# A change to a kernel

A Trainium2 kernel in raw Bass. Each change is traced through the code before it is run; then its result is given, and at the end why.

## The inputs

From the reference program:

~~~python
D_MODEL = 1024
BATCH = 1
SEQ = 512
DEPTH = 2
N_MIXERS = 2
N_DIFF_LAYERS = (DEPTH + 1) // 2
N_SWA_LAYERS = DEPTH // 2
DIFF_HEADS = 8
DIFF_HEAD_DIM = D_MODEL // DIFF_HEADS // 2
DIFF_Q_BLOCK = 128
SWA_Q_HEADS = 16
SWA_KV_HEADS = 4
SWA_GROUP = SWA_Q_HEADS // SWA_KV_HEADS
SWA_HEAD_DIM = D_MODEL // SWA_Q_HEADS
WINDOW = 128
SWA_BLOCK = WINDOW
ROPE_DIM = 64
ROPE_THETA = 10000.0
D_FF = 2816
CONV_WIDTH = 3
PLE_DIM = 256
EPS = 1e-6
DEPTH_2 = 1
CONV_CH = D_MODEL // 2
CONV_WIDTH_2 = 31
N_HEADS = 8
HEAD_DIM = 64
ATTN_WIDTH = N_HEADS * HEAD_DIM
D_FF_2 = ((8 * D_MODEL // 3 + 255) // 256) * 256
Q_BLOCK = 128
COL_SIZES = (2 * CONV_CH,
             ATTN_WIDTH,
             ATTN_WIDTH,
             ATTN_WIDTH,
             N_HEADS,
             D_MODEL,
             D_MODEL)
IN_COLS = sum(COL_SIZES)
COL_SPLITS = tuple(int(s) for s in np.cumsum(COL_SIZES)[:-1])
_drawn_inputs = setup_inputs
def setup_inputs(seed=0):
    out = dict(first_inputs(seed))
    for name, value in second_inputs(seed + 1).items():
        if name != "x":
            out[name + "_2"] = value
    return out
def setup_inputs(seed=0):
    import zlib
    import numpy as np
    out = dict(_drawn_inputs(seed))
    spreads = {}
    factors = {'ple_norm': 5.292,
     'swa_sinks': 8.0,
     'ffn_conv_b': 3.106,
     'g_mix_2': 5.589,
     'b_dw_2': 4.161,
     'g_conv_ln_2': 22.287,
     'b_conv_ln_2': 23.206,
     'g_q_2': 8.0,
     'g_k_2': 8.0,
     'g_ffn_2': 10.949}
    for name, (base, spread) in spreads.items():
        noise = np.random.default_rng([zlib.crc32(name.encode()), seed]).standard_normal(out[name].shape)
        drawn = base * np.exp(spread * noise) if base else spread * noise
        out[name] = __import__('jax').numpy.asarray(drawn.astype(out[name].dtype))
    for name, factor in factors.items():
        out[name] = (out[name] * factor).astype(out[name].dtype)
    return out
~~~

## The kernel

This version passes the check below. Parts that the changes do not touch are left out, as marked.

~~~python
from contextlib import ExitStack
import numpy as np
import concourse.bass as bass
from concourse import mybir
ALU = mybir.AluOpType
ACT = mybir.ActivationFunctionType
F32 = mybir.dt.float32
F32R = mybir.dt.float32r
I32 = mybir.dt.int32
AX = mybir.AxisListType.X
P = 128
T = 512
TB = T // P
# ... lines 14 to 19 left out
RAWS = 2
BANKS = 7
EPS = 1e-6
TAPS = 31
CONV = 512
CT = CONV // P
PADW = T + TAPS - 1
# ... lines 27 to 64 left out
for _name, _n in (("attn_norm", 16), ("ffn_norm", 16), ("ple_norm", 16), ("final_norm", 8),
                  ("g_mix", 8), ("g_ffn", 8), ("subln", 1), ("conv_w", 2 * 4 * 2 * FC),
                  ("sinks", 16), ("b_forget", 1), ("w_dw", TAPS * CT), ("b_dw", CT),
                  ("g_ln", CT), ("b_ln", CT), ("g_q", 1), ("g_k", 1), ("w_f", KC * 8)):
# ... lines 69 to 73 left out
for _name, _n in (("ident", P), ("before", P), ("after", P), ("ones", 1), ("heads", 2),
# ... lines 75 to 78 left out
def constants():
# ... lines 80 to 86 left out
    put("ones", 1)
# ... lines 88 to 98 left out
class Own:
    def __init__(self, eng, sem):
        self.eng, self.sem, self.n = eng, sem, 0
    def step(self, ins):
        ins.then_inc(self.sem, 1)
# ... lines 104 to 122 left out
    bank = banks[j % len(banks)]
    earlier = sum(banks[t % len(banks)] == bank for t in range(j))
    return bank, BEFORE[stage][bank] + earlier + i
def build(nc, xT, pT, posd, wts, par, con, lamd, outT):
    ctx = ExitStack()
    with ctx:
# ... lines 129 to 135 left out
        X = sb("X", [P, KC, T])
# ... lines 137 to 142 left out
        R = sb("R", [P, T])
# ... lines 144 to 147 left out
        AR = sb("AR", [P, 9344])
# ... lines 149 to 172 left out
        PS = ctx.enter_context(nc.psum_tensor("PS", [P, 8, T], F32))
# ... lines 174 to 194 left out
        one = ccon("ones")
        ones = one.broadcast_to((P, P))
# ... lines 197 to 205 left out
        apad = AR[:, 5120:5120 + CT * PADW].rearrange("p (c t) -> p c t", c=CT)
        cvo = ar(7296, 4)
# ... lines 208 to 243 left out
        asig_ready, a_ready, taps_done = sem("asig_ready"), sem("a_ready"), sem("taps_done")
# ... lines 245 to 253 left out
        dve_tap = [sem(f"dve_tap{c}") for c in range(CT)]
# ... lines 255 to 267 left out
        def padded(stage, B, src, t):
# ... lines 269 to 271 left out
            s = src.rearrange("p (n two c) -> p n two c", two=2, c=64)
# ... lines 273 to 352 left out
        def _(pool):
            with pool.Fori(0, SLABS // 4) as i:
                for j in range(4):
                    pool.wait_ge(hi_ready, 4 * i + j + 1)
                    for c in (slice(0, D // 2), slice(D // 2, D)):
                        ins = pool.tensor_tensor(wlo[:, j, c], raw[:, j % RAWS, c],
                                                 f32(whi[:, j, c]), ALU.subtract)
                    ins.then_inc(lo_ready, 1)
        @block.tensor
        def _(pe):
            def mm(out, w, x, start, stop):
                return pe.matmul(out, w, x, start=start, stop=stop)
            def mm3(out, ahi, alo, bhi, blo, start, stop):
                mm(out, ahi, bhi, start, False)
                mm(out, ahi, blo, False, False)
                return mm(out, alo, bhi, False, stop)
# ... lines 369 to 386 left out
            def norm_sum(norm):
                pe.wait_ge(sq_used, KC * (NORMS.index(norm) + 1))
                src, c = (R, TB) if norm == "mix" else (acc, 0)
                for t in range(TB):
                    last = mm(PS[:, 7, c + t:c + t + 1], src[:, t * P:t * P + P], one, True, True)
                last.then_inc(ss_done, 1)
            def spread_norm(norm):
                pe.wait_ge(rcol_ready, NORMS.index(norm) + 1)
                src = {"mix": mixc[:, 0:TB], "final": mixc[:, TB:2 * TB]}.get(norm, rcol)
                if norm == "final":
                    pe.wait_ge(r_ready, NORMS.index("final") + 1)
                for t in range(TB):
                    last = mm(PS[:, 7, t * P:t * P + P], src[:, t:t + 1].broadcast_to((P, P)), ident,
# ... lines 400 to 489 left out
            def scores(kind, g):
# ... lines 491 to 522 left out
                for s, out in enumerate(outs):
                    rows = slice(64 * s, 64 * s + 64)
                    if kind == 3:
                        h = 2 * j + s
                        mm(out, minusR[rows, h:h + 1].broadcast_to((64, P)), cc[rows, keys], False, False)
                for u in range(2):
                    for s, out in enumerate(outs):
# ... lines 530 to 534 left out
                        last = mm(blocks, con[rows, 0, :], con[rows, c:c + len(masks), :], False, u == 1)
# ... lines 536 to 578 left out
            def output_squares(h):
# ... lines 580 to 582 left out
                last = mm(PS[0:8, 6, :], ccon("pick", 7 - h, 15 - h), sq[:, h % 2, :],
                          h in (0, OFIRST), False)
                if h in (OFIRST - 1, 7):
                    pe.wait_ge(epsq_ready, 1 if h < OFIRST else 2)
                    rows = epsq[:, :].rearrange("p (h q) -> p h q", q=4)
                    for q in range(4):
                        last = mm(PS[0:8, 6, q * P:q * P + P], rows[:, :, q], ident, False, q == 3)
                last.then_inc(osum_done, 1)
            def spread_factor(h):
# ... lines 592 to 595 left out
                mm(PS[:, spread_bank(h), :], con_sb[0:8, row:row + 1].broadcast_to((8, P)),
# ... lines 597 to 629 left out
            def head_sums(t):
                bank, _ = tile_of(*qk3(t))
                pe.wait_ge(hsq_ready, t + 1)
                for b in range(TB):
                    last = mm(PS[:, bank, 2 * b:2 * b + 2], sq[:, t % 2, b * P:b * P + P], ccon("heads"),
                              True, True)
                last.then_inc(hsum_done, 1)
            def head_spread(t):
                bank, _ = tile_of(*qk3(t))
                pe.wait_ge(hinv_ready, t + 1)
                for b in range(TB):
                    for s in range(2):
                        one_head = hinv[:, t % 2, 2 * b + s:2 * b + s + 1].broadcast_to((P, 64))
                        last = mm(PS[64 * s:64 * s + 64, bank, b * P:b * P + P], one_head, ident, True, True)
                last.then_inc(hspread, 1)
            def feed_forward(l):
                norm = f"ffn{l}"
                hi, lo, ready = split_of(norm)
                ab = ABUF[l]
                for p, n in enumerate(PARTS):
                    tiles(f"up{l}.{p}", 2 * n, hi, lo, KC, ready if p == 0 else None,
                          norm if p == 0 else None)
                    tiles(f"down{l}.{p}", KC, chunks(Bhi[ab]), chunks(Blo[ab]), n,
                          (act_split, l * FC + PART0[p]))
            def embedding(l):
                stage = f"pp{l}"
                pe.wait_ge(p_split, 2 * l + 2)
                for q in range(2):
                    s, slot, _ = slab_of(stage, 0, q)
                    weights(s)
                    for m in range(4):
                        out = open_tile(stage, 0, 4 * q + m)
                        for k in range(2):
                            c = (2 * m + k) * P
                            last = mm3(out, whi[:, slot, c:c + P], wlo[:, slot, c:c + P],
                                       qkhi[:, 0, k, :], qklo[:, 0, k, :], k == 0, k == 1)
                    last.then_inc(slab_done, 1)
                hi, lo, ready = split_of(f"ple{l}")
                tiles(f"gate{l}", KC, hi, lo, KC, ready, f"ple{l}")
            first_pair("qk1a", "attn0")
            pe.wait_ge(consts_ready, 3)
            values("v1", "attn0", 4, T, (0,))
            norm_sum("attn0")
            values("v1", "attn0", 4, T, (1,), halfway=lambda: spread_norm("attn0"))
            values("v1", "attn0", 4, T, (2, 3))
            scores(1, 0)
            values("v1", "attn0", 4, T, range(4), half=1)
            attention(1, "attn0", ((0, 0, 1), (1, 0, 2)))
            output_squares(7)
            tiles("o1", KC, chunks(Bhi[0]), chunks(Blo[0]), KC, (o_split, 0), lead=3,
                  late=8 - OFIRST, meanwhile=lambda: [spread_factor(h) for h in range(OFIRST, 8)])
            feed_forward(0)
            embedding(0)
            first_pair("kq2a", "attn1", lambda: values("v2", "attn1", 2, 256, (0,), tell=False))
            norm_sum("attn1")
            values("v2", "attn1", 2, 256, (1,), halfway=lambda: spread_norm("attn1"))
            project_qk("kq2", "attn1", 0)
            attention(2, "attn1", ((1, 0, 1),))
            tiles("o2", KC, chunks(Bhi[0]), chunks(Blo[0]), KC, (o_split, 8))
            feed_forward(1)
            embedding(1)
            hi, lo, ready = split_of("final")
            tiles("a3", 4, hi, lo, KC, ready, lead=3)
            def mix_sums():
                norm_sum("final")
                norm_sum("mix")
            tile("a3", 0, 4, hi, lo, KC, halfway=mix_sums)
            tile("a3", 0, 5, hi, lo, KC, halfway=lambda: spread_norm("mix"))
            pe.wait_ge(p_split, 5)
            pe.wait_ge(tile_free[6], 3)
            for k in range(KC):
                last = mm3(PS[0:8, 6, :], wfhi[:, 8 * k:8 * k + 8], wflo[:, 8 * k:8 * k + 8],
                           hi[:, k, :], lo[:, k, :], k == 0, k == KC - 1)
                if k == KC // 2 - 1:
                    spread_norm("final")
            last.then_inc(f_done, 1)
            for t in range(6, 8):
                tile("a3", 0, t, hi, lo, KC)
            for t in range(2):
                project_qk("qk3a", "final", t)
            values("v3", "final", 4, T, (0,))
            head_sums(0)
            head_sums(1)
            values("v3", "final", 4, T, (1,))
            head_spread(0)
            head_spread(1)
            values("v3", "final", 4, T, (2, 3))
            project_qk("qk3", "final", 0)
            attention(3, "final", ((1, 0, 2), (1, 1, 2)))
            tiles("gb3", 8, hi, lo, KC, None)
            def mean():
                for c in range(CT):
                    pe.wait_ge(taps_done, c + 1)
                    last = mm(PS[:, 5, :], ones, cvo[:, c, :], c == 0, c == CT - 1)
                last.then_inc(mean_done, 1)
            def variance():
                for c in range(CT):
                    pe.wait_ge(csq_ready, c + 1)
                    last = mm(PS[:, 6, :], ones, sq[:, c % 2, :], c == 0, c == CT - 1)
                    last.then_inc(var_done, 1)
            def two_tiles(stage, s, slot, first, xhi, xlo):
                weights(s)
                for m in range(2):
                    out = open_tile(stage, 0, first + m)
                    for k in range(4):
                        c = (4 * m + k) * P
                        last = mm3(out, whi[:, slot, c:c + P], wlo[:, slot, c:c + P],
                                   xhi(k), xlo(k), k == 0, k == 3)
                last.then_inc(slab_done, 1)
            pe.wait_ge(o_split, 20)
            for q in range(4):
                s, slot, _ = slab_of("ao3", 0, q)
                two_tiles("ao3", s, slot, 2 * q, lambda k: pthi[:, k, :], lambda k: ptlo[:, k, :])
            for what, n in JOIN:
                s, slot, _ = slab_of("gc3", 0, JOIN_SLAB[what, n])
                first = JOIN_TILE[what, n]
                if what == "gate":
                    weights(s)
                    out = open_tile("gc3", 0, first)
                    for k in range(KC):
                        c = slice(k * P, k * P + P)
                        last = mm3(out, whi[:, slot, c], wlo[:, slot, c], hi[:, k, :], lo[:, k, :],
                                   k == 0, k == KC - 1)
                    last.then_inc(slab_done, 1)
                else:
                    if n == 0:
                        pe.wait_ge(c_split, CT)
                    two_tiles("gc3", s, slot, first, lambda k: qkhi[:, k // 2, k % 2, :],
                              lambda k: qklo[:, k // 2, k % 2, :])
                if (what, n) == ("gate", 1):
                    mean()
                if (what, n) == ("gate", 3):
                    variance()
            tiles("out3", 8, chunks(Bhi[1]), chunks(Blo[1]), KC, (c_split, CT))
            feed_forward(2)
        @block.scalar
        def _(act):
            own = Own(act, act_step)
            def high(s, slot, half):
                act.wait_ge(raw_ready[slot % RAWS], 16 * half + 16)
                act.activation(whi[:, slot, :], raw[:, slot % RAWS, :], ACT.Copy)\
                   .then_inc(hi_ready, 1)
            def used(stage, i, j, more=True):
                s, slot, half = slab_of(stage, i, j)
                act.wait_ge(slab_done, s + 1)
                if more:
                    high(s + RING, slot, half + RING // RAWS)
            def freed(stage, i, j):
                bank, before = tile_of(stage, i, j)
                act.wait_ge(tile_free[bank], before + 2)
            def square_and_high(norm, m, slot):
                n = NORMS.index(norm)
                c = KC * n + m
                if norm in GAIN:
                    name, col = GAIN[norm]
                    act.activation(chunks(Bhi[BUF[norm]])[:, m, :], X[:, m, :], ACT.Copy,
                                   scale=gain(name, col, m)).then_inc(xhi_ready, 1)
                if not (n == 0 and m < 2):
                    act.wait_ge(sq_used, c - 1)
                act.activation(sq[:, slot, :], X[:, m, :], ACT.Square).then_inc(sq_ready, 1)
            def root(norm):
                n = NORMS.index(norm)
                act.wait_ge(ss_done, n + 1)
                act.activation(rootc[:, :], PS[:, 7, 0:TB], ACT.Sqrt, scale=1.0 / D, bias=eps[:, 0:1])\
                   .then_inc(root_ready, 1)
            def rounds(n, body):
                if n == 1:
                    body(0)
                elif n == 2:
                    body(0)
                    body(1)
                else:
                    with act.Fori(0, n) as i:
                        body(i)
            def residual(stage, norm, last=False):
                if norm:
                    act.wait_ge(r_ready, NORMS.index(norm))
# ... lines 807 to 813 left out
            def values(stage, halves, slabs, width):
                for hf in halves:
# ... lines 816 to 824 left out
                    for t in range(TB):
# ... lines 826 to 831 left out
                        for out, src in outs:
                            col = (mixc if stage == "v3" else rcol)[:, t:t + 1]
                            last = act.activation(out, src, ACT.Copy, scale=col)
# ... lines 835 to 933 left out
            def output_high(src, c):
                hi = pthi[:, c, :] if src is OA3 else chunks(Bhi[0])[:, c, :]
                act.wait_ge(o_ready, (OP0[3] if src is OA3 else OP0[2]) + c + 1)
                act.activation(hi, src[:, c, :], ACT.Copy).then_inc(ohi_ready, 1)
            def feed_forward(l, last=False):
                root(f"ffn{l}")
                n0 = l * FC
                for p, n in enumerate(PARTS):
                    stage = f"up{l}.{p}"
                    def body(i):
                        for pair in range(2):
# ... lines 945 to 953 left out
                            if l < 2:
                                act.wait_ge(conv_done, 2 * (n0 + q) + 1)
                                src = cv
                            else:
                                freed(stage, i, 2 * pair)
                                src = us
                            act.activation(us[:, 2 * pair, :] if l < 2 else cv[:, 2 * pair, :],
                                           src[:, 2 * pair, :], ACT.Silu).then_inc(silu_ready, 1)
# ... lines 962 to 1097 left out
            for r in (0, 64):
                ins = act.activation(cc[r:r + 8, :], frow[:, 0, :], ACT.Copy)
            ins.then_inc(cchi_ready, 1)
# ... lines 1101 to 1118 left out
            def join_conv(q):
                used("gc3", 0, JOIN_SLAB["conv", q])
                for m in (2 * q, 2 * q + 1):
                    act.wait_ge(a_ready, CT + m + 1)
# ... lines 1123 to 1126 left out
            for c in range(CT):
# ... lines 1128 to 1130 left out
                act.activation(sq[:, c % 2, :], cvo[:, c, :], ACT.Square).then_inc(csq_ready, 1)
            for m in (2, 3):
                used("gc3", 0, JOIN_SLAB["gate", m])
            act.wait_ge(var_done, CT)
            act.activation(sinT[:, :], PS[:, 6, :], ACT.Sqrt, scale=1.0 / CONV, bias=eps[:, 0:1])\
# ... lines 1136 to 1140 left out
            for c in range(CT):
                act.wait_ge(cn_ready, c + 1)
                own.step(act.activation(cvo[:, c, :], cvo[:, c, :], ACT.Silu,
                                        scale=cpar("g_ln", c), bias=cpar("b_ln", c)))
            own.wait()
            for c in range(CT):
                act.activation(qkhi[:, c // 2, c % 2, :], cvo[:, c, :], ACT.Copy)\
# ... lines 1148 to 1160 left out
        def _(dve):
            own = Own(dve, dve_step)
            tt, stt, ts = dve.tensor_tensor, dve.scalar_tensor_tensor, dve.tensor_scalar
# ... lines 1164 to 1168 left out
            def low(norm, m):
                if norm in GAIN:
# ... lines 1171 to 1174 left out
                    stt(chunks(Blo[b])[:, m, :], X[:, m, :], gain(name, col, m),
                        f32(chunks(Bhi[b])[:, m, :]), ALU.mult, ALU.subtract).then_inc(x_split, 1)
            def add_square(norm, m, slot):
                c = KC * NORMS.index(norm) + m
                dve.wait_ge(sq_ready, c + 1)
                tt(acc[:, :], acc[:, :], sq[:, slot, :], ALU.add).then_inc(sq_used, 1)
# ... lines 1181 to 1200 left out
            def residual(stage, norm):
                if norm:
                    clear_sum()
                def body(i):
                    for j in range(4):
# ... lines 1206 to 1208 left out
                        tt(X[:, m, :], X[:, m, :], PS[:, bank, :], ALU.add)\
# ... lines 1210 to 1213 left out
            def values_low(stage, halves, width):
                n0 = {"v1": 0, "v2": 2 * TB, "v3": 3 * TB}[stage]
                for hf in halves:
                    for t in range(TB):
# ... lines 1218 to 1227 left out
                        for q, (out, src, hi) in enumerate(parts):
                            col = (mixc if stage == "v3" else rcol)[:, t:t + 1]
                            ins = stt(out, src, col, f32(hi), ALU.mult, ALU.subtract)
                            if q == 0 and len(parts) == 2:
                                own.step(ins)
                        ins.then_inc(tile_free[bank], 1)
# ... lines 1234 to 1239 left out
            def rope(stage, t, n):
# ... lines 1241 to 1250 left out
                tt(qraw[:, b, :], qraw[:, b, :], swap[:, b, :], ALU.add).then_inc(rope_ready, 1)
            def q_low(n, b, which):
                dve.wait_ge(qhi_ready, n + 1)
                stt(qklo[:, b, which, :], qraw[:, n % 2, :], (QSCALE, 1.0)[which],
                    f32(qkhi[:, b, which, :]), ALU.mult, ALU.subtract).then_inc(q_ready, 1)
            def maxima(kind, g):
                nb = band(kind, g % 4)[1]
                for s in range(2):
                    n = SC0[kind] + 2 * g + s
                    dve.wait_ge(score_done, n + 1)
                    src, c = PS[:, score_bank(kind, n), 0:nb * P], n % 4
                    if kind == 2:
                        own.step(dve.tensor_reduce(nmax[:, 4 + c:5 + c], src, AX, ALU.max,
                                                   negate=True))
                    else:
                        dve.tensor_reduce(nmax[:, c:c + 1], src, AX, ALU.max, negate=True)\
# ... lines 1267 to 1277 left out
            def normalise(kind, g):
# ... lines 1279 to 1282 left out
                if kind == 2:
                    dve.wait_ge(sink_ready, g + 1)
                    own.step(tt(rsum[:, c:c + 2], rsum[:, c:c + 2], rsum[:, 4 + c:6 + c], ALU.add))
                    own.wait()
                if kind == 1:
                    own.step(dve.reciprocal(rinv[:, c + 1:c + 2], rsum[:, c + 1:c + 2]))
                    own.wait()
                    own.step(stt(rinv[:, c:c + 1], sum1[:, g:g + 1], lam[:, 5:6], rinv[:, c + 1:c + 2],
                                 ALU.mult, ALU.mult))
                    own.wait()
                    stt(pr[:, b + 1, :], pr[:, b + 1, :], rinv[:, c:c + 1], pr[:, b, :],
                        ALU.mult, ALU.add).then_inc(prob_ready, 1)
# ... lines 1295 to 1311 left out
            def normed_low(h):
                dve.wait_ge(ohi_ready, h + 1)
                stt(chunks(Blo[0])[:, h, :], OA[:, h, :], gs[:, 0:1], f32(chunks(Bhi[0])[:, h, :]),
# ... lines 1315 to 1318 left out
            def square_sums(a, b):
                stt(epsq[:, a:b], sum1[:, a:b], P * EPS, sum1[:, a:b], ALU.mult, ALU.mult)\
                    .then_inc(epsq_ready, 1)
            def output_low(src, c):
                hi, lo = ((pthi[:, c, :], ptlo[:, c, :]) if src is OA3 else
                          (chunks(Bhi[0])[:, c, :], chunks(Blo[0])[:, c, :]))
                dve.wait_ge(ohi_ready, OP0[3 if src is OA3 else 2] + c + 1)
                tt(lo, src[:, c, :], f32(hi), ALU.subtract).then_inc(o_split, 1)
# ... lines 1327 to 1368 left out
            def feed_forward(l):
                factor(f"ffn{l}")
                n0 = l * FC
                for p, n in enumerate(PARTS):
                    stage = f"up{l}.{p}"
                    def body(i):
                        for pair in range(2):
# ... lines 1376 to 1379 left out
                            if l < 2:
                                for u in range(2):
                                    c, x = cv[:, 2 * pair + u, :], us[:, 2 * pair + u, :]
                                    dve.wait_ge(mid_ready, 2 * (n0 + q) + u + 1)
                                    own.step(stt(c[:, 1:T], x[:, 0:T - 1], conv_w[:, l, 0, u, bass.ds(q, 1)],
                                                 c[:, 1:T], ALU.mult, ALU.add))
                                    own.wait()
                                    stt(c[:, 0:T - 1], x[:, 1:T], conv_w[:, l, 2, u, bass.ds(q, 1)],
                                        c[:, 0:T - 1], ALU.mult, ALU.add).then_inc(conv_done, 1)
# ... lines 1389 to 1412 left out
            def embedding(l, nxt):
                factor(f"ple{l}")
                clear_sum()
                for m in range(KC + 2):
# ... lines 1417 to 1419 left out
                    if 1 <= m <= KC:
# ... lines 1421 to 1424 left out
                        tt(X[:, c, :], X[:, c, :], PS[:, 7, :], ALU.add).then_inc(ple_added, 1)
# ... lines 1426 to 1457 left out
            own.step(ts(A[:, 3, :], A[:, 1, :], 1.0 / (2 * np.pi), MAGIC, ALU.mult, ALU.add))
# ... lines 1459 to 1464 left out
            for c in (c1, c2, c3):
                own.step(stt(A[:, 1, :], A[:, 3, :], -c, A[:, 1, :], ALU.mult, ALU.add))
# ... lines 1467 to 1474 left out
            own.step(ts(A[:, 2, :], A[:, 2, :], -1.0, np.pi / 2, ALU.mult, ALU.add))
# ... lines 1476 to 1480 left out
            dve.tensor_reduce(lam[:, 0:2], M, AX, ALU.add).then_inc(consts_ready, 1)
            factor("attn0")
            dve.wait_ge(trig_ready, 3)
            own.step(tt(lam[:, 4:5], lam[:, 3:4], lam[:, 2:3], ALU.subtract))
            own.wait()
            own.step(ts(lam[:, 5:6], lam[:, 4:5], -LAM_INIT, None, ALU.add))
            own.step(ts(gs[:, 0:1], cpar("subln"), 1.0 - LAM_INIT, None, ALU.mult))
            own.step(ts(gs[:, 1:2], cpar("g_q"), QSCALE, None, ALU.mult))
            own.step(dve.tensor_copy(gs[:, 2:3], cpar("g_k")))
            own.step(ts(sinT[:, :], sinT[:, :], ccon("sign"), None, ALU.mult))
            own.wait()
            def rope_tables():
                own.step(tt(rC, cosT[:, :], R[:, :], ALU.mult))
                own.step(tt(rS, sinT[:, :], R[:, :], ALU.mult))
                own.wait()
            rope_tables()
            for t in range(2):
                rope("qk1a", t, t)
            for t in range(2):
                q_low(t, 0, t)
            values_low("v1", (0,), T)
            maxima(1, 0)
            normalise(1, 0)
            values_low("v1", (1,), T)
            rope("qk1", 0, 2)
            q_low(*place_of(1, 0))
            attention(1)
            square_sums(4 * OFIRST, 32)
            invert_output_root(True)
            for h in (6, 7):
                norm_output(h)
            for h in (6, 7):
                normed_low(h)
            residual("o1", "ffn0")
            feed_forward(0)
            embedding(0, "attn1")
            zero_padding("v2")
            factor("attn1")
            rope_tables()
            for t in range(2):
                rope("kq2a", t, QT0[2] + t)
            for t in range(2):
                q_low(QT0[2] + t, 0, 1 - t)
            values_low("v2", (0,), 256)
            maxima(2, 0)
            rope("kq2", 0, QT0[2] + 2)
            attention(2)
            output_low(OA, 7)
            residual("o2", "ffn1")
            feed_forward(1)
            embedding(1, "final")
            own.step(dve.memset(apad[:, :, 0:TAPS - 1], 0.0))
            dve.wait_ge(phi_ready, 5)
            tt(wflo[:, :], cpar("w_f", 0, KC * 8), f32(wfhi[:, :]), ALU.subtract).then_inc(p_split, 1)
            own.step(dve.memset(R[:, :], 0.0))
            own.wait()
            for m in range(KC):
                c = KC * NORMS.index("mix") + m
                dve.wait_ge(sq_ready, c + 1)
                tt(R[:, :], R[:, :], sq[:, m % 2, :], ALU.add).then_inc(sq_used, 1)
                dve.wait_ge(sq_used, c + 1)
            def mix_factors():
                dve.wait_ge(ss_done, NORMS.index("mix") + 1)
                own.step(ts(mixc[:, 0:TB], PS[:, 7, TB:2 * TB], 1.0 / D, None, ALU.mult))
                own.step(ts(mixc[:, TB:2 * TB], PS[:, 7, 0:TB], 1.0 / D, EPS, ALU.mult, ALU.add))
                own.wait()
                stt(mixc[:, 0:TB], mixc[:, TB:2 * TB], EPS, mixc[:, 0:TB], ALU.mult, ALU.add)\
                    .then_inc(mixc_ready, 1)
                dve.wait_ge(root_ready, NORMS.index("mix") + 1)
                dve.reciprocal(mixc[:, :], mixc[:, :]).then_inc(rcol_ready, 2)
                dve.wait_ge(rspread, NORMS.index("mix"))
                dve.tensor_copy(R[:, :], PS[:, 7, :]).then_inc(r_ready, 1)
                dve.wait_ge(r_ready, NORMS.index("mix"))
            mix_factors()
            def final_norm():
                dve.wait_ge(rspread, NORMS.index("mix") + 1)
                for m in range(KC):
                    ins = stt(X[:, m, :], X[:, m, :], cpar("final_norm", m), PS[:, 7, :], ALU.mult, ALU.mult)
                ins.then_inc(r_ready, 1)
            queue = [(c + u, w) for c in (0, 2) for w in range(TAPS) for u in range(2)]
# ... lines 1561 to 1573 stand in the diff
                        ins.then_inc(dve_tap[c], 1)
            def gate_a(q):
                b = 3 * (q % 2)
                dve.wait_ge(asig_ready, q + 1)
                bank, before = tile_of("a3", 0, 2 * q)
                dve.wait_ge(tile_free[bank], before + 2)
                tt(apad[:, q, TAPS - 1:], atmp[:, b, :], atmp[:, b + 2, :], ALU.mult)\
                    .then_inc(a_ready, 1)
            for q in range(4):
                if q >= 2:
                    dve.wait_ge(a_ready, q - 1)
                for u in (1, 0) if q < 3 else (0, 1):
                    done("a3", 0, 2 * q + u)
                    scaled(atmp[:, 3 * (q % 2) + u, :], "a3", 0, 2 * q + u)
                if q:
                    gate_a(q - 1)
            gate_a(3)
            dve.wait_ge(a_ready, 4)
            def head_scaled(t):
                done(*qk3(t))
                bank, _ = tile_of(*qk3(t))
                if t >= 2:
                    dve.wait_ge(q_ready, QT0[3] + t - 1)
                tt(qraw3[:, t % 2, :], PS[:, bank, :], R[:, :], ALU.mult).then_inc(rope_ready, 1)
            dve.wait_ge(f_done, 1)
            own.step(tt(frow[:, 0, :], PS[0:8, 6, :], R[0:8, :], ALU.mult))
            own.wait()
            own.step(ts(frow[:, 0, :], frow[:, 0, :], cpar("b_forget")[0:8], None, ALU.add))
            own.wait()
            ts(frow[:, 2, :], frow[:, 0, :], 0.0, None, ALU.min).then_inc(f_lin, 1)
            dve.wait_ge(f_lin, 1)
            final_norm()
            zero_padding("v3")
            taps(4)
            head_scaled(0)
            dve.wait_ge(f_exp, 1)
            own.step(tt(frow[:, 2, :], frow[:, 2, :], frow[:, 1, :], ALU.subtract))
            own.wait()
            own.step(dve.memset(frow[:, 1, :], 1.0))
            own.wait()
            dve.tensor_tensor_scan(frow[:, 0, :], frow[:, 1, :], frow[:, 2, :], 0.0, ALU.mult, ALU.add)\
                .then_inc(cum_ready, 1)
            dve.wait_ge(cum_ready, 1)
            def head_inverse(t):
                dve.wait_ge(hroot_ready, t + 1)
                dve.reciprocal(hinv[:, t % 2, :], hinv[:, t % 2, :]).then_inc(hinv_ready, 1)
            def head_norm(t):
                bank, _ = tile_of(*qk3(t))
                dve.wait_ge(hspread, t + 1)
                dve.wait_ge(rope_ready, QT0[3] + t + 1)
                tt(qraw3[:, t % 2, :], qraw3[:, t % 2, :], PS[:, bank, :], ALU.mult)\
                    .then_inc(tile_free[bank], 1)
            def head_low(t):
                _, b, u = place_of(3, t)
                dve.wait_ge(qhi_ready, QT0[3] + t + 1)
                stt(qklo[:, b, u, :], qraw3[:, u, :], gs[:, 1 + u:2 + u], f32(qkhi[:, b, u, :]),
                    ALU.mult, ALU.subtract).then_inc(q_ready, 1)
            head_scaled(1)
            taps(6)
            for t in range(2):
                head_inverse(t)
            taps(6)
            for t in range(2):
                head_norm(t)
            dve.wait_ge(cchi_ready, 1)
            for r in (32, 96):
                ins = tt(cc[r:r + 8, :], frow[:, 0, :], f32(cc[0:8, :]), ALU.subtract)
            ins.then_inc(cc_ready, 1)
            for t in range(2):
                head_low(t)
            taps(10)
            values_low("v3", (0,), T)
            head_scaled(2)
            head_inverse(2)
            attention(3)
            for c in range(4):
                output_low(OA3, c)
            dve.wait_ge(o_split, 20)
            for m in range(8):
                done("gb3", 0, m)
                if m >= 2:
                    dve.wait_ge(sig_ready, 2 * KC + m - 1)
                scaled(t3[:, m % 2, :], "gb3", 0, m)
                taps(TAPS_A_TILE)
            dve.wait_ge(sig_ready, 3 * KC)
            def gate_attention(q):
                done("ao3", 0, q)
                for m in (2 * q, 2 * q + 1):
                    bank, _ = tile_of("ao3", 0, m)
                    tt(G[:, m, :], G[:, m, :], PS[:, bank, :], ALU.mult).then_inc(tile_free[bank], 1)
            for q in range(4):
                gate_attention(q)
                taps(-(-len(queue) // (4 - q)))
            def join_scaled(m):
                done("gc3", 0, JOIN_SLAB["gate", m])
                if m >= 6:
                    dve.wait_ge(a_ready, CT + m - 5)
                scaled(t6[:, m % 6, :], "gc3", 0, JOIN_TILE["gate", m])
            def join_conv(q):
                done("gc3", 0, JOIN_SLAB["conv", q])
                for u in range(2):
                    m = 2 * q + u
                    dve.wait_ge(sig_ready, 3 * KC + m + 1)
                    bank, before = tile_of("gc3", 0, JOIN_TILE["conv", q] + u)
                    t = t6[:, m % 6, :]
                    tt(t, t, PS[:, bank, :], ALU.mult).then_inc(tile_free[bank], 1)
                    dve.wait_ge(tile_free[bank], before + 2)
                    tt(G[:, m, :], G[:, m, :], t, ALU.add).then_inc(a_ready, 1)
                for u in range(2):
                    m = 2 * q + u
                    dve.wait_ge(chi_ready, CT + m + 1)
                    tt(chunks(Blo[1])[:, m, :], G[:, m, :], f32(chunks(Bhi[1])[:, m, :]), ALU.subtract)\
                        .then_inc(c_split, 1)
            dve.wait_ge(taps_done, CT)
            for m in range(2):
                join_scaled(m)
            dve.wait_ge(mean_done, 1)
            for c in range(CT):
                stt(cvo[:, c, :], PS[:, 5, :], -1.0 / CONV, cvo[:, c, :], ALU.mult, ALU.add)\
                    .then_inc(cen_ready, 1)
            for m in (2, 3):
                join_scaled(m)
            dve.wait_ge(croot_ready, 1)
            own.step(dve.reciprocal(cosT[:, :], sinT[:, :]))
            own.wait()
            dve.wait_ge(cen_ready, CT)
            for c in range(CT):
                tt(cvo[:, c, :], cvo[:, c, :], cosT[:, :], ALU.mult).then_inc(cn_ready, 1)
            join_scaled(4)
            for c in range(CT):
                dve.wait_ge(chi_ready, c + 1)
                tt(qklo[:, c // 2, c % 2, :], cvo[:, c, :], f32(qkhi[:, c // 2, c % 2, :]),
                   ALU.subtract).then_inc(c_split, 1)
            join_scaled(5)
            own.wait()
            for what, n in JOIN[6:]:
                if what == "gate":
                    join_scaled(n)
                else:
                    join_conv(n)
            residual("out3", "ffn2")
            feed_forward(2)
def slabs_of(inputs):
    out = np.empty((SLABS, P, D), np.float32)
    at = [0]
    def put(a):
        out[at[0]] = a.reshape(P, -1)
        at[0] += 1
    def tiles(w, cols, nk=KC, rows=None):
        w = w[:, cols] if rows is None else w[rows][:, cols]
        w = w.reshape(nk, P, P).transpose(1, 0, 2)
        s = np.zeros((P, KC, P), np.float32)
        s[:, :nk] = w
        put(s)
    def wide(w, cols, slabs):
        w = w[:, cols]
        kk = KC // slabs
        for q in range(slabs):
            put(w[q * kk * P:(q + 1) * kk * P].reshape(kk, P, -1).transpose(1, 0, 2))
    def group(w, nk, per):
        n = w.shape[1] // P
        v = w.reshape(nk, P, n, P).transpose(1, 2, 0, 3)
        for q in range(0, n, per):
            put(v[:, q:q + per])
    col = lambda m, base=0: slice(base + m * P, base + m * P + P)
    def feed(up, down):
        ff = FC * P
        for p, n in enumerate(PARTS):
            for c in range(PART0[p], PART0[p] + n):
                tiles(up, col(c))
                tiles(up, col(c, ff))
            for m in range(KC):
                tiles(down, col(m), n, slice(PART0[p] * P, (PART0[p] + n) * P))
    def layer_tail(l):
        feed(inputs["ffn_w_up"][l], inputs["ffn_w_down"][l])
        group(inputs["ple_w_proj"][l], 2, 4)
        for m in range(KC):
            tiles(inputs["ple_w_gate"][l], col(m))
    w = inputs["diff_w_qkv"][0]
    for h in range(8):
        tiles(w, col(h))
        tiles(w, col(h, D))
        if h == 0:
            for hf in range(2):
                wide(w, slice(2 * D + hf * T, 2 * D + hf * T + T), 4)
    for m in range(KC):
        tiles(inputs["diff_w_o"][0], col(m))
    layer_tail(0)
    pairs = [(j, j + 4) if j < 4 else (j + 4, j + 8) for j in range(8)]
    order = np.concatenate([np.arange(64) + 64 * h for pair in pairs for h in pair])
    w = inputs["swa_w_qkv"][0]
    for m in range(8):
        if m < 2:
            tiles(w, col(m, D))
        tiles(w, order[m * P:m * P + P])
        if m == 0:
            wide(w, slice(1280, 1536), 2)
    for m in range(KC):
        tiles(inputs["swa_w_o"][0][order], col(m))
    layer_tail(1)
    w = inputs["w_in_2"][0]
    for c in range(CT):
        tiles(w, col(c))
        tiles(w, col(c, CONV))
# ... lines 1778 to 1844 left out
~~~

## The check

Each version is built for the chip and then run in the instruction-level simulator with its race detector on. The run must end, and the outputs must be finite and agree with the reference within bounds. A version can fail by a data race, a semaphore race, a deadlock, NaN or inf, wrong values, a read of memory that it has not written, or a refusal by the build. The simulator fills memory that was never written with NaN and refuses most reads of bytes that still belong to an earlier tile.

## Change 1, to the kernel above

~~~diff
--- before.py
+++ after.py
@@ -1561,13 +1561,15 @@
             def taps(n):
                 for _ in range(min(n, len(queue))):
                     c, w = queue.pop(0)
-                    src, out = apad[:, c, w:w + T], cvo[:, c, :]
+                    src = apad[:, c, w:w + T]
+                    sums = PS[:, 2 + c, :] if c >= 2 else cvo[:, c, :]
+                    out = cvo[:, c, :] if w == TAPS - 1 else sums
                     k = cpar("w_dw", w * CT + c)
                     if w == 0:
                         ins = ts(out, src, k, cpar("b_dw", c), ALU.mult, ALU.add)
                     else:
                         dve.wait_ge(dve_tap[c], w)
-                        ins = stt(out, src, k, out, ALU.mult, ALU.add)
+                        ins = stt(out, src, k, sums, ALU.mult, ALU.add)
                     if w == TAPS - 1:
                         ins.then_inc(taps_done, 1)
                     else:
~~~

### Trace

1. The diff has one hunk, inside `taps(n)`. `src` is unchanged. A new `sums` is `PS[:, 2 + c, :]` for c in {2, 3}, that is PSUM banks 4 and 5, else `cvo[:, c, :]`. `out` is `cvo[:, c, :]` at w = 30, else `sums`. The `stt` now reads `sums` and writes `out`. Semaphores `dve_tap[c]` and `taps_done` keep their increments. Shapes stay [128, 512] fp32, one 2 KiB bank each.

2. Values. For c = 2: w = 0 writes bank 4 with `ts(out, src, k, b_dw)`; w = 1 waits `dve_tap[2]` >= 1, reads bank 4, writes bank 4; w = 30 waits for 30, reads bank 4, writes `cvo[:, 2, :]`, increments `taps_done`. For c = 0: `sums` is `cvo`, as before. The arithmetic is unchanged, provided nobody else writes banks 4 and 5 between w = 0 and w = 30.

3. Operand legality. The `stt` has one PSUM tensor input (`sums`) and one SBUF input (`src`); the Trainium skill's PSUM page allows VectorE one PSUM tensor input and 4-byte writes. `k` is a pointer scalar. All operands start at partition 0. Legal.

4. When are banks 4 and 5 held? The queue is `[(c + u, w) for c in (0, 2) for w in range(TAPS) for u in range(2)]`: 62 entries for c = 0, 1, then 62 for c = 2, 3, alternating. Calls: `taps(4)` -> 4, `taps(6)` -> 10, `taps(6)` -> 16, `taps(10)` -> 26. Then `attention(3)`, whose body is left out and may call taps. Then eight `taps(TAPS_A_TILE)` in gb3, then four calls in ao3, the last taking all that remain (`4 - q` = 1 at q = 3). So the sums in banks 4 and 5 begin at entry 62 and end in ao3, q = 3.

5. Where is entry 62 reached? `TAPS_A_TILE` and `attention(3)` are left out. After the 26 entries, 98 remain for attention, gb3 and ao3. If attention takes none and a gb3 tile takes x, the ao3 loop takes a quarter of the rest at each of four steps. For entry 62 to come after all gb3 tiles, 8x must be at most 36 without taps in attention. Either way the c = 2, 3 chains run through ao3, or end earlier in gb3 or attention.

6. Who else uses banks 4 and 5 there? `BANKS = 7`, and `bank = banks[j % len(banks)]`, with `banks` chosen per stage in left-out lines. Is it possible that gb3 and ao3 rotate over all seven banks, 0 to 6? `mean()` accumulates in `PS[:, 5, :]` and `variance()` in `PS[:, 6, :]`, during the gc3 JOIN, with only `taps_done` waits in front of `mean()`. Such fixed use of banks 5 and 6 with no `tile_free` wait shows that gc3 tiles avoid banks 5 and 6, so a late stage has a restricted list. For gb3 and ao3 the list is not printed.

7. Does any line order TensorE against the new accesses? `open_tile` presumably waits on `tile_free[bank]`, but the taps neither wait on nor increment a `tile_free`. In ao3, `two_tiles` opens tiles 2q and 2q + 1 for q = 0..3, eight tiles. Over seven banks, tiles 4 and 5 land in banks 4 and 5 or, shifted, some tiles do. TensorE runs ahead: its waits are `o_split` >= 20, weights and free banks. While the DVE chain sits in bank 4 between w values, TensorE writes that bank with `start` true, with no semaphore between the two. That is an unordered access to the same bytes, besides a bank collision as the skill's PSUM page describes. It would also replace partial sums.

8. Could the lists leave 4 and 5 free? Then gb3's eight tiles would use at most banks 0-3, 6. The PSUM hazard with `mean()` itself closes: it waits `taps_done` >= 1..4, and the last tap's read of bank 5 precedes that increment. With c = 2 finishing before c = 3, `taps_done` reaches 4 only after (3, 30), but `mean()`'s first matmul needs only `taps_done` >= 1, and c = 0 gives that long before.

9. That last point needs tracing. `mean()` at c = 0 waits `taps_done` >= 1, met by (0, 30), then writes bank 5 with start true while c = 3 may still sum in bank 5. What holds TensorE back? `mean()` follows ("gate", 1) in JOIN, after all ao3 tiles. The gate tiles need free banks and slabs. ao3's last tiles are freed in `gate_attention(3)`, which precedes the last `taps(...)` on DVE; gc3 gate tiles 0 and 1 can be opened on banks freed earlier. DVE's `join_scaled(0)` comes after `dve.wait_ge(taps_done, CT)`, but TensorE does not need it to write two tiles. So matmul c = 0 into bank 5 has no printed wait behind the c = 3 taps of ao3 q = 3, unless they finished earlier.

10. Forecast: bank 5 is shared by the c = 3 sums and `mean()`, whose first wait is satisfied by channel 0's finished taps. That unordered pair shows on the printed lines, and tile traffic in banks 4 and 5 adds to it if the lists include them. A data race is expected first; wrong values would only follow it.

Verdict before the run: it fails with a data race (chance of passing: 7 in 100).

### Result

The version failed with a data race.

~~~text
PsumBankConflict: PSUM bank conflict (core 0): PE WRITE(PS) and the earlier DVE READ(PS) both use PSUM bank 5, partitions 0-31, and nothing orders them: the earlier instruction is DVE instruction #1646 and engine PE is only synchronized with DVE instructions through #1634.
Prior Instruction I-16871 : DVE TensorScalarPtr wait:S[dve_tap3]>=30 out=[dt.float32@AR_set+8832:[[9344, 128], [1, 512]]] in=[dt.float32@AR_set+6776:[[9344, 128], [1, 512]], dt.float32@par_sb_set+565:[[644, 128], [1, 1]], dt.float32@PS_set+2560:[[4096, 128], [1, 512]]] op0=AluOpType.mult reverse0=False op1=AluOpType.add reverse1=False apply_transpose=False is_tensor_scalar_addr=False is_scalar_tensor_tensor=True is_tensor_tensor_scan=False negate_second_output=False  update:S[taps_done]++1
Current Instruction I-8101 :  PE Matmult wait:S[taps_done]>=1 out=[dt.float32@PS_set+2560:[[4096, 128], [1, 512]]] in=[dt.float32@AR_set+7296:[[9344, 128], [1, 512]], dt.float32@con_sb_set+384:[[413, 128], [0, 128]]] start_tensor_calc=True stop_tensor_calc=False tile_size=(128, 128) tile_position=(0, 0) 
~~~

## Why change 1 failed

Another version passed the same check. Against the failing version:

~~~diff
--- before.py
+++ after.py
@@ -720,7 +720,7 @@
             def mean():
                 for c in range(CT):
                     pe.wait_ge(taps_done, c + 1)
-                    last = mm(PS[:, 5, :], ones, cvo[:, c, :], c == 0, c == CT - 1)
+                    last = mm(PS[:, 7, :], ones, cvo[:, c, :], c == 0, c == CT - 1)
                 last.then_inc(mean_done, 1)
             def variance():
                 for c in range(CT):
@@ -1691,7 +1691,7 @@
                 join_scaled(m)
             dve.wait_ge(mean_done, 1)
             for c in range(CT):
-                stt(cvo[:, c, :], PS[:, 5, :], -1.0 / CONV, cvo[:, c, :], ALU.mult, ALU.add)\
+                stt(cvo[:, c, :], PS[:, 7, :], -1.0 / CONV, cvo[:, c, :], ALU.mult, ALU.add)\
                     .then_inc(cen_ready, 1)
             for m in (2, 3):
                 join_scaled(m)
~~~

The change puts channel 3's running sum in `PS[:, 2 + c, :]`, bank 5, which is where `mean()` writes `PS[:, 5, :]`. In the message both operands are `PS_set+2560`, and 2560 / 512 = 5.

The first `mean()` matmul has c = 0, `start_tensor_calc=True` and waits `taps_done` >= 1. The queue runs channels 0 and 1 to the end before 2 and 3, so channel 0's last tap meets that wait. Channel 3's last tap, DVE #1646 (`wait:S[dve_tap3]>=30`), still reads bank 5. PE was synchronized only through #1634, 12 instructions earlier, likely by a `tile_free` wait in between; that line is not printed.

In the kernel before the change, these taps summed in SBUF `cvo`, so no tap touched bank 5, and `taps_done` >= c + 1 was enough for the matmul's read of `cvo`.

Both hunks move the mean to bank 7: the matmul's target and the `stt` that reads it. This cures the pair. The order of `taps_done` is unchanged and still covers the read of `cvo`.

The deciding rule is in the message: same bank, nothing orders them. A chip could be harmed: the Trainium skill's PSUM page gives `PSUM_COLLISION` and wrong data for overlapping engines on one bank and quadrant, and the early matmul could also overwrite the partial sum. Not run on a chip.

The trace in hindsight. The forecast was right. Step 9 decided it: the c = 0 matmul needs only `taps_done` >= 1 while channel 3 still sums in bank 5.

Step 8 is false in "The PSUM hazard with `mean()` itself closes": the first write waits for 1, not 4; step 9 corrects this.

Step 7 is false in "That is an unordered access": it rests on bank lists left out, and the passing version keeps the sums in banks 4 and 5, so the checker found no such traffic. That doubt, repeated in step 10, is settled there.

Step 9's "banks freed earlier" is a guess; the message shows PE synchronized through #1634, 12 before #1646. Step 6's inference on gc3 banks also rested on left-out lists.

To carry over. When an accumulator moves into a PSUM bank, list every fixed user of that bank. For a counting semaphore shared by several channels, check that the first write's wait value covers the last access of the channel holding that bank.
